# A change to a kernel

A Trainium2 kernel in Tile for eight cores. Each change is traced through the code before it is run; then its result is given, and at the end why.

## The inputs

From the reference program:

~~~python
D_MODEL = 1024
BATCH = 1
SEQ = 256
DEPTH = 2
CHUNK = 64
N_MIXERS = 2
LRU_WIDTH = D_MODEL
LRU_BLOCKS = 8
LRU_BLOCK = LRU_WIDTH // LRU_BLOCKS
CONV_WIDTH = 4
LRU_C = 8.0
FOX_HEADS = 16
FOX_HEAD_DIM = D_MODEL // FOX_HEADS
Q_BLOCK = 2 * CHUNK
D_FF = 7 * D_MODEL // 2
N_EXPERTS = 8
TOP_K = 2
RMS_EPS = 1e-6
N_LRU = (DEPTH + 1) // 2
N_FOX = DEPTH // 2
N_DENSE = (DEPTH + 1) // 2
N_MOE = DEPTH // 2
kernel_name = "hybrid_rglru_fox_moe_trunk"
_drawn_inputs = setup_float32
def setup_float32(seed: int = 0) -> dict:
    key = jax.random.key(0)
    ks = jax.random.split(key, 24)
    f32 = jnp.float32
    nrm = lambda k, shape, s: jax.random.normal(k, shape, f32) * s
    D = D_MODEL
    u = jax.random.uniform(ks[8], (N_LRU, LRU_WIDTH), f32, minval=0.9, maxval=0.999)
    a0 = u ** (1.0 / LRU_C)
    log_lambda = jnp.log(a0) - jnp.log1p(-a0)
    return {
        "x": nrm(ks[0], (BATCH, SEQ, D), 1.0),
        "norm_mix": 1.0 + nrm(ks[1], (DEPTH, D), 0.01),
        "norm_ffn": 1.0 + nrm(ks[2], (DEPTH, D), 0.01),
        "lru_w_in": nrm(ks[3], (N_LRU, D, 2 * LRU_WIDTH), D ** -0.5),
        "lru_conv_w": nrm(ks[4], (N_LRU, CONV_WIDTH, LRU_WIDTH), CONV_WIDTH ** -0.5),
        "lru_conv_b": nrm(ks[5], (N_LRU, LRU_WIDTH), 0.01),
        "lru_w_a": nrm(ks[6], (N_LRU, LRU_BLOCKS, LRU_BLOCK, LRU_BLOCK), LRU_BLOCK ** -0.5),
        "lru_b_a": nrm(ks[7], (N_LRU, LRU_WIDTH), 0.01),
        "lru_w_x": nrm(ks[9], (N_LRU, LRU_BLOCKS, LRU_BLOCK, LRU_BLOCK), LRU_BLOCK ** -0.5),
        "lru_b_x": nrm(ks[10], (N_LRU, LRU_WIDTH), 0.01),
        "lru_log_lambda": log_lambda,
        "lru_w_out": nrm(ks[11], (N_LRU, LRU_WIDTH, D), LRU_WIDTH ** -0.5),
        "fox_w_in": nrm(ks[12], (N_FOX, D, 4 * D + FOX_HEADS), D ** -0.5),
        "fox_b_f": jax.random.uniform(ks[13], (N_FOX, FOX_HEADS), f32, minval=1.0, maxval=6.0),
        "fox_q_gain": 1.0 + nrm(ks[14], (N_FOX, FOX_HEAD_DIM), 0.01),
        "fox_k_gain": 1.0 + nrm(ks[15], (N_FOX, FOX_HEAD_DIM), 0.01),
        "fox_w_out": nrm(ks[16], (N_FOX, D, D), D ** -0.5),
        "ffn_w_gate": nrm(ks[17], (N_DENSE, D, D_FF), D ** -0.5),
        "ffn_w_up": nrm(ks[18], (N_DENSE, D, D_FF), D ** -0.5),
        "ffn_w_down": nrm(ks[19], (N_DENSE, D_FF, D), D_FF ** -0.5),
        "moe_router": nrm(ks[20], (N_MOE, D, N_EXPERTS), D ** -0.5),
        "moe_w_gate": nrm(ks[21], (N_MOE, N_EXPERTS, D, D_FF), D ** -0.5),
        "moe_w_up": nrm(ks[22], (N_MOE, N_EXPERTS, D, D_FF), D ** -0.5),
        "moe_w_down": nrm(ks[23], (N_MOE, N_EXPERTS, D_FF, D), D_FF ** -0.5),
    }
def setup_float32(seed=0):
    import zlib
    import numpy as np
    out = dict(_drawn_inputs(seed))
    spreads = {}
    factors = {'lru_b_a': 8.0, 'lru_b_x': 4.031, 'fox_q_gain': 4.012, 'fox_k_gain': 4.042}
    for name, (base, spread) in spreads.items():
        noise = np.random.default_rng([zlib.crc32(name.encode()), seed]).standard_normal(out[name].shape)
        drawn = base * np.exp(spread * noise) if base else spread * noise
        out[name] = __import__('jax').numpy.asarray(drawn.astype(out[name].dtype))
    for name, factor in factors.items():
        out[name] = (out[name] * factor).astype(out[name].dtype)
    return out
def setup_inputs():
    return {k: jnp.asarray(v).astype(jnp.bfloat16) for k, v in setup_float32(0).items()}
~~~

## The kernel

This version passes the check below. Parts that the changes do not touch are left out, as marked.

~~~python
from concourse import mybir
from concourse.masks import make_identity
import concourse.bass as bass
import concourse.dve_ops as dve_ops
BF = mybir.dt.bfloat16
F32 = mybir.dt.float32
HF = mybir.dt.float16
ACTF = mybir.ActivationFunctionType
ALU = mybir.AluOpType
AX = mybir.AxisListType
ALLC = ("core_a", "core_b", "hbm")
G = [list(range(8))]
# ... lines 13 to 34 left out
def kernel(tc, ins, outs):
    nc = tc.nc
    S, D, FF, E = 256, 1024, 448, 8
    FT, FP = 4, 112
    bulk_dmas = []
    def bulk(out, in_, depth=4):
        i = nc.sync.dma_start(out=out, in_=in_)
        if len(bulk_dmas) >= depth:
            tc.add_manual_dep(i.ins, bulk_dmas[-depth].ins.name,
                              mybir.DependencyInfo(mybir.DependencyClass.Sync, mybir.DependencyReason.DATA),
                              reason="keep the DMA queue short")
        bulk_dmas.append(i)
# ... lines 47 to 49 left out
    with (
        tc.sbuf_pool(name="const", bufs=1) as cp,
        tc.sbuf_pool(name="moea", bufs=1) as ma,
        tc.psum_pool(name="ps", bufs=8) as pp,
    ):
        fp = early.enter_context(tc.sbuf_pool(name="ffnw", bufs=1))
        wp = early.enter_context(tc.sbuf_pool(name="wts", bufs=1))
        ap0 = early.enter_context(tc.sbuf_pool(name="act", bufs=1))
# ... lines 58 to 61 left out
        NOSYNC = mybir.DependencyInfo(mybir.DependencyClass.NoSync, mybir.DependencyReason.DATA)
        def act(*args, **kw):
            i = nc.scalar.activation(*args, **kw)
            if act_state["pending"] is not None:
                tc.add_manual_dep(i.ins, act_state["pending"].ins.name, NOSYNC, reason="table set")
                act_state["pending"] = None
            act_state["last"] = i
            return i
        def table(name):
            p = nc.scalar.preload_act_table_set(name)
# ... lines 72 to 77 stand in the diff
            @staticmethod
            def tile(shape, dt, name, tag=None):
                n = mybir.dt.size(dt)
                for d in shape[1:]:
                    n *= d
                if n <= 512 or name.endswith("_r") or name == "x0s" or name == "dgc":
                    return ap0.tile(shape, dt, name=name, tag=tag or name)
                if n <= 1056:
                    return p1k.tile(shape, dt, name=name, tag="t1k")
                if n <= 2048:
                    return p2k.tile(shape, dt, name=name, tag="t2k")
                return p4k.tile(shape, dt, name=name, tag="t4k")
        def bank(name, dt=F32, n=512):
            return pp.tile([128, n], dt, name=name, tag="b")
        ident = cp.tile([128, 128], BF, name="ident")
        make_identity(nc, ident[:])
        xt = ap.tile([128, 2, D], BF, name="xt")
        for n in range(2):
            nc.sync.dma_start(out=xt[:, n], in_=ins["x"][0][n * 128 : n * 128 + 128, :])
        pid = nc.sync.partition_id()
        prm = ap0.tile([40, 128], BF, name="prm")
        prm0 = ap0.tile([16, 128], BF, name="prm0")
        nc.vector.memset(prm[:], 0.0)
        prm2 = ap0.tile([4, 128], BF, name="prm2")
        nc.scalar.dma_start(out=prm0[:], in_=ins["norm_mix"][:, :].rearrange("l (k p) -> (l k) p", p=128))
        nc.scalar.dma_start(out=prm[32:36, :], in_=ins["lru_conv_w"][0])
        for r, nm in ((36, "lru_conv_b"), (37, "lru_b_a"), (38, "lru_b_x"), (39, "lru_log_lambda")):
            nc.gpsimd.dma_start(out=prm[r : r + 1, :], in_=ins[nm][:, :])
        nc.gpsimd.dma_start(out=prm[16:18, :], in_=ins["norm_ffn"][:, :])
        w_in = wp.tile([128, 8, 2, 128], BF, name="w_in")
        for j in (1, 0):
            nc.sync.dma_start(
                out=w_in[:, :, j, :],
                in_=ins["lru_w_in"][0][:, bass.ds(pid * 128 + j * D, 128)].rearrange("(k p) c -> p k c", p=128))
        w_a = wp.tile([128, 2, 128], BF, name="w_a")
        nc.sync.dma_start(out=w_a[:, 0, :], in_=ins["lru_w_a"][0, 0])
        nc.sync.dma_start(out=w_a[:, 1, :], in_=ins["lru_w_x"][0, 0])
        wo1 = wp.tile([128, 8, 128], BF, name="wo1")
        for hk in range(2):
            bulk(wo1[:, hk * 4 : hk * 4 + 4], ins["lru_w_out"][0].rearrange("(k p) c -> p k c", p=128)[:, hk * 4 : hk * 4 + 4])
        xs = ap.tile([128, 2, 128], BF, name="xs")
        nc.sync.dma_start(out=xs[:], in_=ins["x"][0][:, bass.ds(pid * 128, 128)].rearrange("(n p) d -> p n d", p=128))
        wfg = fp.tile([128, 8, FF], BF, name="wfg")
        wfu = fp.tile([128, 8, FF], BF, name="wfu")
        for w, nm in ((wfg, "ffn_w_gate"), (wfu, "ffn_w_up")):
            for hk in range(4):
                bulk(w[:, hk * 2 : hk * 2 + 2, :],
                     ins[nm][0].rearrange("(k p) f -> p k f", p=128)[:, hk * 2 : hk * 2 + 2, :])
        wfd = fp.tile([FP, FT, D], BF, name="wfd")
        for hk in range(4):
            bulk(wfd[:, hk, :], ins["ffn_w_down"][0][hk * FP : hk * FP + FP, :])
        nc.sync.dma_start(out=prm2[0:1, :], in_=ins["norm_mix"][1:2, bass.ds(pid * 128, 128)])
        for r, nm in ((1, "fox_q_gain"), (2, "fox_k_gain")):
            for h in range(2):
                nc.gpsimd.dma_start(out=prm2[r : r + 1, h * 64 : h * 64 + 64], in_=ins[nm][:, :])
# ... lines 133 to 165 left out
        one128 = cp.tile([128, 128], BF, name="one128")
        nc.vector.memset(one128[:], 1.0)
        ustr = cp.tile([128, 128], BF, name="ustr")
# ... lines 169 to 171 left out
        iot = cp.tile([128, 512], HF, name="iot")
        nc.gpsimd.iota(iot[:], pattern=[[1, 512]], base=0, channel_multiplier=0, allow_small_or_imprecise_dtypes=True)
        ones1 = ap0.tile([128, 1], F32, name="ones1")
        nc.vector.memset(ones1[:], 1.0)
        identf = ap0.tile([128, 128], F32, name="identf")
        nc.vector.tensor_copy(identf[:], ident[:])
        epst = cp.tile([128, 1], F32, name="epst")
        nc.vector.memset(epst[:], EPS)
        tiny = ap0.tile([128, 1], F32, name="tiny")
        nc.vector.memset(tiny[:], 1e-30)
        WB = 2 * 7168 + 8192
        def load_expert(pool, e, off):
            wg = pool.tile([128, 8, FF], BF, name="wg%d" % e, offset=off)
            wu = pool.tile([128, 8, FF], BF, name="wu%d" % e, offset=off + 7168)
            wd = pool.tile([128, FT, D], BF, name="wd%d" % e, offset=off + 14336)
            nc.gpsimd.memset(wd[0:64, 3, :], 0.0)
            for w, nm in ((wg, "moe_w_gate"), (wu, "moe_w_up")):
                for hk in range(4):
                    bulk(w[:, hk * 2 : hk * 2 + 2, :],
                         ins[nm][0, e].rearrange("(k p) f -> p k f", p=128)[:, hk * 2 : hk * 2 + 2, :])
            src = ins["moe_w_down"][0, e]
            for hk in range(3):
                bulk(wd[:, hk, :], src[hk * 128 : hk * 128 + 128, :])
            bulk(wd[64:128, 3, :], src[384:448, :])
            return wg, wu, wd
        experts = [load_expert(ma, e, e * WB) for e in range(4)]
        def allgather(name, mine, small=None):
            every = ap.tile([128, 8, S], mine.dtype, name=name)
            shared = [every[:]]
            if small is not None:
                sev = ap.tile([128, 8, 2], F32, name=name + "_ss")
                shared.append(sev[:])
            with tc.collective(replica_groups=G, shared_outs=shared, sems=len(shared)) as cc:
                inc = cc.remote_dma_broadcast_einops(every[:], mine, remote_sem=cc.sems[0], repeat="R p f -> S p R f")
                if small is not None:
                    inc2 = cc.remote_dma_broadcast_einops(sev[:], small, remote_sem=cc.sems[1], repeat="R p f -> S p R f")
                cc.wait_inc(cc.sems[0], inc, acquire=[every[:]])
                if small is not None:
                    cc.wait_inc(cc.sems[1], inc2, acquire=[sev[:]])
            if small is None:
                return every
            return every, sev
        def local_ss(xr, name):
            sq = ap.tile([128, S], F32, name=name + "_sq")
            act(sq[:], xr, ACTF.Square)
            ps = bank(name + "_lss")
            for n in range(2):
                nc.tensor.matmul(ps[:, n : n + 1], lhsT=sq[:, n * 128 : n * 128 + 128], rhs=ones1[:], start=True, stop=True)
# ... lines 220 to 232 stand in the diff
            for n in range(2):
                nc.tensor.matmul(ps[:, n * 128 : n * 128 + 128], lhsT=rb[:, n], rhs=identf[:], start=True, stop=True)
            rs = ap.tile([128, S], F32, name=name + "_rs")
            nc.scalar.copy(rs[:], ps[:, 0:S])
            return rs
        def total(sev, name):
            ss = ap.tile([128, 2], F32, name=name + "_sst")
            nc.vector.tensor_reduce(ss[:], sev[:].rearrange("p r n -> p n r"), AX.X, ALU.add)
            return ss[:]
        def finish(name, ps, resid, residg, g):
            xg = ap.tile([128, S], HF, name=name + "_g")
# ... lines 244 to 250 stand in the diff
            nc.gpsimd.tensor_scalar(o[:], x[:], g, None, ALU.mult)
            return o
        def warm(b, n, src):
            for _ in range(n):
                nc.tensor.matmul(b[:, 0 : src.shape[-1]], lhsT=one128[:], rhs=src, start=True, stop=True)
        ss0 = ap.tile([128, 2], F32, name="ss0")
# ... lines 257 to 267 stand in the diff
            for kk in range(4):
                k = hk * 4 + kk
                for n in range(2):
                    nc.tensor.transpose(tp[:, kk * S + n * 128 : kk * S + n * 128 + 128], xt[:, n, k * 128 : k * 128 + 128], ident[:])
# ... lines 272 to 278 stand in the diff
        nc.vector.tensor_copy(pv[:], pps[:, 0:40])
        g_ffn0, g_ffn1 = pv[:, 16:17], pv[:, 17:18]
        dgc = ap.tile([128, 4, 128], BF, name="dgc")
        for j in range(4):
# ... lines 283 to 287 left out
        act(sp[:, 3:4], sp[:, 2:3], ACTF.Exp)
        act(sp[:, 4:5], sp[:, 3:4], ACTF.Ln, bias=1.0)
        table("exp_and_others")
        nc.vector.tensor_tensor(sp[:, 5:6], sp[:, 1:2], sp[:, 4:5], ALU.add)
        nsp4, psp4 = sp[:, 6:7], sp[:, 7:8]
        nc.vector.tensor_scalar(nsp4, sp[:, 5:6], -4.0, None, ALU.mult)
        nc.vector.tensor_scalar(psp4, sp[:, 5:6], 4.0, None, ALU.mult)
# ... lines 295 to 312 stand in the diff
        for j in range(2):
            nc.tensor.matmul(gp[:, j * S : j * S + S], lhsT=w_a[:, j, :], rhs=xcb[:], start=True, stop=True)
        y2 = ap.tile([128, S], F32, name="y2")
        nc.vector.tensor_tensor(y2[:], yy[:], yy[:], ALU.mult)
        nc.vector.tensor_scalar(y2[:], y2[:], 0.044715, 1.0, ALU.mult, ALU.add)
        nc.vector.tensor_tensor(y2[:], y2[:], yy[:], ALU.mult)
        th = ap.tile([128, 2, S], F32, name="th")
        for j in range(2):
            act(th[:, j], gp[:, j * S : j * S + S], ACTF.Tanh, bias=hb[:, j : j + 1], scale=0.5)
        tl = ap.tile([128, S], F32, name="tl")
        act(tl[:], th[:, 0], ACTF.Tanh, bias=psp4, scale=psp4)
        aa = ap.tile([128, S], F32, name="aa")
        act(aa[:], th[:, 0], ACTF.Exp, bias=nsp4, scale=nsp4)
        gy = ap.tile([128, S], F32, name="gy")
        act(gy[:], y2[:], ACTF.Tanh, scale=0.7978845608028654)
        table(LNEXP)
        gx = ap.tile([128, S], F32, name="gx")
        nc.vector.scalar_tensor_tensor(gx[:], th[:, 1], 1.0, xcb[:], ALU.add, ALU.mult)
        lv = ap.tile([128, S], F32, name="lv")
        nc.vector.tensor_tensor(lv[:], aa[:], aa[:], ALU.mult)
        nc.vector.scalar_tensor_tensor(lv[:], lv[:], 1.0, tl[:], ALU.add, ALU.mult)
        l1 = ap.tile([128, S], F32, name="l1")
        act(l1[:], lv[:], ACTF.Ln, bias=tiny[:])
        ml = ap.tile([128, S], F32, name="ml")
        act(ml[:], l1[:], ACTF.Exp, scale=0.5)
# ... lines 338 to 343 stand in the diff
        nc.vector.tensor_tensor(g1[:], hs[:], gy[:], ALU.mult)
        tps = bank("tps", BF, 1024)
        for n in range(2):
            nc.tensor.transpose(tps[:, n * 128 : n * 128 + 128], xs[:, n, :], ident[:])
        x0s = ap.tile([128, S], F32, name="x0s")
        nc.scalar.copy(x0s[:], tps[:, 0:S])
        x0g = scaled(x0s, g_ffn0, "x0g")
        pps = bank("pps", BF, 1024)
        nc.tensor.transpose(pps[:, 0:3], prm2[0:3], ident[0:3, 0:3])
        pv2 = ap.tile([128, 4], F32, name="pv2")
        nc.scalar.copy(pv2[:, 0:3], pps[:, 0:3])
        g_mix1 = pv2[:, 0:1]
        qg = ap.tile([128, 1], F32, name="qg")
        nc.gpsimd.tensor_scalar(qg[:], pv2[:, 1:2], 0.125, None, ALU.mult)
# ... lines 358 to 364 stand in the diff
        x1b, x1q, x1s = out_proj("x1", wo1, g1a, x0s, x0g, g_ffn0, g1[:])
# ... lines 366 to 372 stand in the diff
                for jj in range(2):
                    j = hj * 2 + jj
# ... lines 375 to 381 stand in the diff
        rs1b = rs1[0:FP].unsqueeze(1).broadcast_to([FP, 2, S])
        for hj in range(2):
            z = ap.tile([FP, 2, S], F32, name="z", tag="z%d" % hj)
            nc.vector.tensor_tensor(z[:], gps[hj][0:FP].rearrange("p (j t) -> p j t", j=2), rs1b, ALU.mult)
            sg = ap.tile([FP, 2, S], F32, name="sg", tag="sg%d" % hj)
            act(sg[:], z[:], ACTF.Silu)
            nc.vector.tensor_tensor(sg[:], sg[:], rs1b, ALU.mult)
            nc.vector.tensor_tensor(af[:, hj * 2 : hj * 2 + 2], ups[hj][0:FP].rearrange("p (j t) -> p j t", j=2), sg[:], ALU.mult)
        def rs_partials(name, banks, resid, residg, g):
            snd = ap.tile([128, 8, S], HF, name=name + "_snd")
            for i, b in enumerate(banks):
                dst = snd[:, 2 * i : 2 * i + 2].rearrange("p a t -> p (a t)")
                if i % 2 == 0:
                    nc.vector.tensor_copy(dst, b[:])
                else:
                    nc.scalar.copy(dst, b[:])
            rcv = ap.tile([128, 8, S], HF, name=name + "_rcv")
            with tc.collective(replica_groups=G, shared_outs=[rcv[:]], sems=1) as cc:
                (r,) = cc.sems
# ... lines 401 to 407 stand in the diff
        dbanks = [bank("fd") for _ in range(4)]
        for hj in range(2):
            for i, b in enumerate(dbanks):
                for a in range(2):
                    dt = 2 * i + a
                    for j in (2 * hj, 2 * hj + 1):
                        nc.tensor.matmul(b[:, a * S : a * S + S], lhsT=wfd[:, j, dt * 128 : dt * 128 + 128], rhs=af[:, j],
                                         start=(j == 0 and a == 0), stop=(j == FT - 1 and a == 1), skip_group_check=True)
        table(LNEXP)
        x2b, x2q, x2s = rs_partials("x2", dbanks, x1s, x1g, g_mix1)
        x2a, x2e = allgather("x2a", x2b[:], x2q[:])
        wrf = ap0.tile([128, E], F32, name="wrf")
        nc.gpsimd.tensor_scalar(wrf[:], wr[:], g_ffn1, None, ALU.mult)
        qz = ap.tile([128, 2, S], HF, name="qz", tag="qz")
        nc.gpsimd.memset(qz[:], 0.0)
# ... lines 423 to 429 stand in the diff
                                 start=(k == 0), stop=(k == 7))
        kp, qp = bank("kp"), bank("qp")
        for b, j in ((kp, 1), (qp, 0)):
            for k in range(8):
# ... lines 434 to 436 left out
        nc.vector.tensor_scalar(ev[:], ss2, EPS / D, EPS * EPS, ALU.mult, ALU.add)
        evb = ap.tile([128, 2, 128], BF, name="evb")
        nc.vector.tensor_copy(evb[:], ev[:].unsqueeze(2).broadcast_to([128, 2, 128]))
        rt, rb2 = rstd(ss2, "n2")
        fz = ap.tile([128, 2, 2], F32, name="fz")
        for n in range(2):
            nc.vector.scalar_tensor_tensor(fz[:, n], fgp[:, n * 2 : n * 2 + 2], rt[:, n : n + 1], bf2[:], ALU.mult, ALU.add)
# ... lines 444 to 447 left out
        act(fe[:], fa[:], ACTF.Exp)
        fl = ap.tile([128, 4], F32, name="fl")
        act(fl[:], fe[:], ACTF.Ln, bias=1.0)
# ... lines 451 to 457 left out
        nc.gpsimd.tensor_copy(lfb[:, 1], llo[:].unsqueeze(2).broadcast_to([128, 4, 128]))
        nc.vector.tensor_copy(lfb[:, 0], lhi[:].unsqueeze(2).broadcast_to([128, 4, 128]))
        nrm = {}
        for nm, b in (("k", kp), ("q", qp)):
            sq_ = ap.tile([128, S], F32, name=nm + "sq")
            act(sq_[:], b[:, 0:S], ACTF.Square)
            ssb = bank(nm + "ss")
# ... lines 465 to 469 left out
        for nm in ("k", "q"):
            ln_ = ap.tile([128, S], F32, name=nm + "ln")
            act(ln_[:], nrm[nm][:, 0:S], ACTF.Ln)
            rr[nm] = ap.tile([128, S], F32, name=nm + "rr")
            act(rr[nm][:], ln_[:], ACTF.Exp, scale=-0.5)
        table("exp_and_others")
        scb = [bank("sc%d" % qb) for qb in range(2)]
        for qb in range(2):
            for h in range(2):
                nk = (qb + 1) * 128
                o = scb[qb][:, h * S : h * S + nk]
                for n in range(qb + 1):
                    for hl in range(2):
                        nc.tensor.matmul(o[:, n * 128 : nk], lhsT=lfb[:, hl, n * 2 + h, :], rhs=ucum[:, n, n * 128 : nk],
                                         start=(h == 0 and n == 0 and hl == 0), stop=False, skip_group_check=True)
                nc.tensor.matmul(o[:, qb * 128 : nk], lhsT=ident[:], rhs=cmask[:], start=False, stop=False, skip_group_check=True)
        kn = ap.tile([128, S], HF, name="kn")
        nc.vector.scalar_tensor_tensor(kn[:], kp[:, 0:S], pv2[:, 2:3], rr["k"][:], ALU.mult, ALU.mult)
# ... lines 488 to 498 stand in the diff
                nc.tensor.matmul(vf[:, n * 128 : n * 128 + 128], lhsT=x2a[:, k, n * 128 : n * 128 + 128], rhs=wvf[:, k, 0:128],
                                 start=(k == 0), stop=(k == 7))
        rs2 = spread(rb2, "n2")
# ... lines 502 to 507 stand in the diff
        dg = ap.tile([128, 2, 2, 128], HF, name="dg")
        for qb in range(2):
            nk = (qb + 1) * 128
            scv = scb[qb][:].rearrange("p (h k) -> p h k", h=2)[:, :, 0:nk]
# ... lines 512 to 528 stand in the diff
        ptp = [bank("ptp0"), bank("ptp1")]
        slots = [(0, 0, 0), (0, 1, 0), (1, 0, 0), (1, 0, 1), (1, 1, 0), (1, 1, 1)]
        for i, (qb, h, kb) in enumerate(slots):
            b = ptp[0] if i < 2 else ptp[1]
            ii = i if i < 2 else i - 2
# ... lines 534 to 540 stand in the diff
            for c, (i, (_, h, kb)) in enumerate(mm):
                nc.tensor.matmul(oT[:, qb * 128 : qb * 128 + 128], lhsT=vz[:, kb, h, :], rhs=pT[:, i], start=(c == 0), stop=(c == len(mm) - 1))
        og = ap.tile([128, S], HF, name="og")
        nc.vector.scalar_tensor_tensor(og[:], gth[:], 1.0, oT[:, 0:S], ALU.add, ALU.mult)
# ... lines 545 to 594 stand in the diff
        nc.vector.tensor_tensor(M12[:].rearrange("p n s e -> p (n s) e"), iot[:, 0:8].unsqueeze(1).broadcast_to([128, 4, 8]),
                                i8f[:].rearrange("p n s -> p (n s)").unsqueeze(2).broadcast_to([128, 4, 8]), ALU.is_equal)
        M = cp.tile([128, 2, 8], BF, name="M")
        nc.vector.tensor_tensor(M[:], M12[:, :, 0], M12[:, :, 1], ALU.add)
        rps = mbk[5]
# ... lines 600 to 604 left out
        rk = cp.tile([128, 3, 8], F32, name="rk")
        nc.vector.tensor_copy(rk[:].rearrange("p a b -> p (a b)"), rps[:, 0:24])
        no = cp.tile([128, 2, 8], F32, name="no")
        nc.vector.tensor_scalar(no[:, 0], rk[:, 2], 1.0, None, ALU.max)
# ... lines 609 to 638 stand in the diff
        early.close()
        with tc.sbuf_pool(name="moeb", bufs=1, reuse_waits="tile") as mb:
            experts += [load_expert(mb, e, (e - 4) * WB) for e in range(4, 8)]
            ypk = ma.tile([128, 8, 768], BF, name="ypk", offset=0)
# ... lines 643 to 646 left out
            def onehot(e):
                Pe = cp.tile([128, 2, S], BF, name="Pe", tag="Pe%d" % (e % 2))
                for n in range(2):
                    o, i = Pe[:, n], iot[:, 0:S]
                    if e >= 2:
                        o, i = o.shape_from_register(s1["v"][e]), i.shape_from_register(s1["v"][e])
                    nc.vector.tensor_scalar(o, i, rkp[:, n, e : e + 1], rt3[:, n : n + 1], ALU.is_equal, ALU.mult)
                Pes[e] = Pe
            def gather(e, part):
                if part == 0:
                    hgs[e] = cp.tile([128, 8, S], BF, name="hg", tag="hg%d" % (e % 2))
                hg = hgs[e]
                for i in (2 * part, 2 * part + 1):
                    b = mbk[i % 2]
                    for kk in range(2):
                        k = 2 * i + kk
                        for n in range(2):
                            nc.tensor.matmul(b[:, kk * S : kk * S + S].shape_from_register(s1["t"][e]), lhsT=x3a[:, k, n, :],
                                             rhs=Pes[e][:, n, :].shape_from_register(s1["t"][e]), start=(n == 0), stop=(n == 1))
                    dst = hg[:, 2 * i : 2 * i + 2]
                    if i % 2 == 0:
                        nc.vector.tensor_copy(dst.shape_from_register(s2["v"][e]), two_d(b[:]).shape_from_register(s2["v"][e]))
                    else:
                        act(dst.shape_from_register(s2["s"][e]), two_d(b[:]).shape_from_register(s2["s"][e]), ACTF.Copy)
            FO = (0, 128, 256, 320)
            def gate_up(e, hj):
                wg, wu, _ = experts[e]
                if hj == 0:
                    ams[e] = cp.tile([128, FT, S], BF, name="am", tag="am%d" % (e % 2))
                am = ams[e]
                gpt, upt = mbk[2 + hj * 2], mbk[3 + hj * 2]
                for dst, w in ((gpt, wg), (upt, wu)):
                    for jj in range(2):
                        f0 = FO[hj * 2 + jj]
                        for k in range(8):
                            nc.tensor.matmul(dst[:, jj * S : jj * S + S].shape_from_register(s1["t"][e]), lhsT=w[:, k, f0 : f0 + 128],
                                             rhs=hgs[e][:, k, :].shape_from_register(s1["t"][e]), start=(k == 0), stop=(k == 7))
                sg = cp.tile([128, 2, S], BF, name="msg", tag="msg%d" % hj)
                act(sg[:].shape_from_register(s2["s"][e]), two_d(gpt[:]).shape_from_register(s2["s"][e]), ACTF.Silu)
                for jj in range(2):
                    nc.vector.custom_op(dve_ops.TENSOR_MUL_SAT, out=am[:, hj * 2 + jj].shape_from_register(s1["v"][e]),
                                        in0=upt[:, jj * S : jj * S + S].shape_from_register(s1["v"][e]),
                                        in1=sg[:, jj].shape_from_register(s1["v"][e]), s0=BIG, s1=-BIG)
            offs = {}
            def down(e, part):
                wd = experts[e][2]
# ... lines 693 to 699 stand in the diff
                            nc.tensor.matmul(b[:, a * S : a * S + S].shape_from_register(s1["t"][e]), lhsT=wd[:, j, dt * 128 : dt * 128 + 128],
                                             rhs=ams[e][:, j, :].shape_from_register(s1["t"][e]), start=(j == 0), stop=(j == FT - 1))
                    src = two_d(b[:])
                    if i % 2 == 0:
                        nc.vector.tensor_copy(ypk[:, 2 * i : 2 * i + 2, bass.ds(offs[e][0], S)], src)
                    else:
                        nc.scalar.copy(ypk[:, 2 * i : 2 * i + 2, bass.ds(offs[e][1], S)], src)
            CT = cp.tile([128, 2, 512], BF, name="CT")
            ct2 = cp.tile([128, 512], BF, name="ct2")
            C = cp.tile([128, 4, S], BF, name="C")
            def combine_weights():
                nc.vector.tensor_tensor(dv[:], m8[:, :, 1], m8[:, :, 0], ALU.subtract)
                nc.vector.tensor_tensor(dv[:], dv[:], rt3[:], ALU.mult)
                act(th2[:], dv[:], ACTF.Exp)
                table("silu_and_others")
                t21 = cp.tile([128, 2], F32, name="t21")
                nc.vector.tensor_scalar(t21[:], th2[:], 1.0, None, ALU.add)
                w12 = cp.tile([128, 2, 2], F32, name="w12")
                nc.vector.reciprocal(w12[:, :, 0], t21[:])
                nc.vector.tensor_tensor(w12[:, :, 1], w12[:, :, 0], th2[:], ALU.mult)
                sl = cp.tile([128, 2, 8], F32, name="sl")
                nc.vector.tensor_tensor(sl[:], rk[:, 0:2], no[:, 1:2].broadcast_to([128, 2, 8]), ALU.add)
                slm = cp.tile([128, 2, 2, 8], F32, name="slm")
                nc.vector.tensor_tensor(slm[:], M12[:], sl[:].unsqueeze(2).broadcast_to([128, 2, 2, 8]), ALU.mult)
                s12 = cp.tile([128, 2, 2], F32, name="s12")
                nc.vector.tensor_reduce(s12[:], slm[:], AX.X, ALU.add)
                for n in range(2):
                    nc.gpsimd.tensor_scalar(CT[:, n], iot[:], s12[:, n, 0:1], w12[:, n, 0:1], ALU.is_equal, ALU.mult)
                    nc.gpsimd.tensor_scalar(ct2[:], iot[:], s12[:, n, 1:2], w12[:, n, 1:2], ALU.is_equal, ALU.mult)
                    nc.gpsimd.tensor_tensor(CT[:, n], CT[:, n], ct2[:], ALU.add)
            def combine_matrix():
                for i in range(2):
                    b = mbk[i]
# ... lines 733 to 736 left out
                                             start=True, stop=True)
                    dst = C[:, 2 * i : 2 * i + 2].rearrange("p a b -> p (a b)")
                    if i == 0:
# ... lines 740 to 760 stand in the diff
                if e > 0:
                    down(e - 1, 0)
                if e < 7:
# ... lines 764 to 772 left out
            down(7, 1)
            rcv = ma.tile([128, 8, 512], BF, name="rcv", offset=WB)
            with tc.collective(replica_groups=G, shared_outs=[rcv[:]], sems=1) as cc:
# ... lines 776 to 782 stand in the diff
                                     start=(r == 0), stop=(r == 7))
            tsb = cp.tile([128, 4, 128], BF, name="tsb", tag="msg0")
            nc.vector.tensor_copy(tsb[:, 0:2].rearrange("p a d -> p (a d)"), tsp[:, 0:256])
            nc.scalar.copy(tsb[:, 2:4].rearrange("p a d -> p (a d)"), tsp[:, 256:512])
            for n in range(2):
                for sb in range(4):
                    nc.tensor.matmul(fps[:, n * 128 : n * 128 + 128], lhsT=C[:, sb, n * 128 : n * 128 + 128], rhs=tsb[:, sb, :],
                                     start=(sb == 0), stop=(sb == 3))
            yo = cp.tile([128, 2, 128], BF, name="yo")
            for n in range(2):
                nc.vector.tensor_tensor(yo[:, n], fps[:, n * 128 : n * 128 + 128], x3t[:, n], ALU.add)
            ya = [ma.tile([128, 8, 128], BF, name="ya%d" % n, offset=2 * WB + n * 2048) for n in range(2)]
            with tc.collective(replica_groups=G, shared_outs=[ya[0][:], ya[1][:]], sems=2) as cc:
                incs = [cc.remote_dma_broadcast_einops(ya[n][:], yo[:, n], remote_sem=cc.sems[n], repeat="R p d -> S p R d") for n in range(2)]
                for n in range(2):
                    cc.wait_inc(cc.sems[n], incs[n], acquire=[ya[n][:]])
            nc.sync.dma_start(out=outs[0][0][0:128, :], in_=ya[0][:].rearrange("p r d -> p (r d)"))
            nc.scalar.dma_start(out=outs[0][0][128:256, :], in_=ya[1][:].rearrange("p r d -> p (r d)"))
~~~

## The check

Each version is built for the chip and then run in the instruction-level simulator with its race detector on. The run must end, and the outputs must be finite and agree with the reference within bounds. A version can fail by a data race, a semaphore race, a deadlock, NaN or inf, wrong values, a read of memory that it has not written, or a refusal by the build. The simulator fills memory that was never written with NaN and refuses most reads of bytes that still belong to an earlier tile. Tile gives a tile its slot at its first write; tiles of one tag take their slots in the order in which the code first writes them, while other ready work may be reordered; a deadlock over slots is found when the kernel is built.

## Change 1, to the kernel above

~~~diff
--- before.py
+++ after.py
@@ -72,6 +72,8 @@
             if act_state["last"] is not None:
                 tc.add_manual_dep(p.ins, act_state["last"].ins.name, NOSYNC, reason="table set")
             act_state["pending"] = p
+        def order(first, second):
+            tc.add_manual_dep(second.ins, first.ins.name, NOSYNC, reason="order on one engine")
         LNEXP = "natural_log_exp_and_others"
         table(LNEXP)
         class ap:
@@ -220,13 +222,15 @@
             o = ap.tile([128, 2], F32, name=name + "_lso")
             nc.vector.tensor_copy(o[:], ps[:, 0:2])
             return o
-        def rstd(ss, name):
+        def rstd(ss, name, after=None):
             rt = ap.tile([128, 2], F32, name=name + "_rt")
             ln = ap.tile([128, 2], F32, name=name + "_lnt")
             act(ln[:], ss, ACTF.Ln, bias=epst[:], scale=1.0 / D)
             act(rt[:], ln[:], ACTF.Exp, scale=-0.5)
             rb = ap.tile([128, 2, 128], F32, name=name + "_rb")
-            nc.vector.tensor_copy(rb[:], rt[:].unsqueeze(2).broadcast_to([128, 2, 128]))
+            i = nc.vector.tensor_copy(rb[:], rt[:].unsqueeze(2).broadcast_to([128, 2, 128]))
+            if after is not None:
+                order(after, i)
             return rt, rb
         def spread(rb, name):
             ps = bank(name + "_rsp")
@@ -244,7 +248,7 @@
             nc.vector.scalar_tensor_tensor(xg[:], ps, g, residg[:], ALU.mult, ALU.add)
             xr = ap.tile([128, S], F32, name=name + "_r")
             nc.vector.tensor_tensor(xr[:], ps, resid[:], ALU.add)
-            warm(bank(name + "_wm"), 5, xg[:])
+            warm(bank(name + "_wm"), 6, xg[:])
             return xg, local_ss(xr[:], name), xr
         def scaled(x, g, name):
             o = ap.tile([128, S], F32, name=name + "_r")
@@ -257,11 +261,10 @@
         for n in range(2):
             junk = p2k.tile([128, D], BF, name="junk", tag="t2k")
             act(junk[:], xt[:, n], ACTF.Square, accum_out=ss0[:, n : n + 1])
-        rt0, rb0 = rstd(ss0[:], "n0")
         pps = bank("pps", BF, 1024)
         nc.tensor.transpose(pps[:, 0:16], prm0[:], ident[0:16, 0:16])
         gm = ap.tile([128, 16], F32, name="gm")
-        nc.vector.tensor_copy(gm[:], pps[:, 0:16])
+        gm_i = nc.vector.tensor_copy(gm[:], pps[:, 0:16])
         xT = ap.tile([128, 8, S], HF, name="xT")
         for hk in range(2):
             tp = bank("tp", BF, 1024)
@@ -272,7 +275,10 @@
             src = tp[:].rearrange("p (k t) -> p k t", k=4)
             for kk in range(4):
                 k = hk * 4 + kk
-                nc.vector.tensor_scalar(xT[:, k], src[:, kk], gm[:, k : k + 1], None, ALU.mult)
+                xT_i = nc.vector.tensor_scalar(xT[:, k], src[:, kk], gm[:, k : k + 1], None, ALU.mult)
+                if k == 4:
+                    x4_i = xT_i
+        rt0, rb0 = rstd(ss0[:], "n0", after=x4_i)
         pps = bank("pps", BF, 1024)
         nc.tensor.transpose(pps[:, 0:40], prm[:], ident[0:40, 0:40])
         pv = cp.tile([128, 40], F32, name="pv")
@@ -295,18 +301,18 @@
         hb = ap.tile([128, 2], F32, name="hb")
         nc.vector.tensor_scalar(hb[:], pv[:, 37:39], 0.5, None, ALU.mult)
         rs0 = spread(rb0, "n0")
-        yx = bank("yx")
+        yx = [bank("yb"), bank("xb")]
         for j in (1, 0):
             for k in range(8):
-                nc.tensor.matmul(yx[:, j * S : j * S + S], lhsT=w_in[:, k, j, :], rhs=xT[:, k], start=(k == 0), stop=(k == 7))
+                nc.tensor.matmul(yx[j][:, 0:S], lhsT=w_in[:, k, j, :], rhs=xT[:, k], start=(k == 0), stop=(k == 7))
         xpad = ap.tile([128, S + 4], HF, name="xpad", tag="xpad")
         nc.vector.memset(xpad[:, 0:4], 0.0)
-        nc.vector.tensor_tensor(xpad[:, 4:], yx[:, S:], rs0[:], ALU.mult)
+        nc.vector.tensor_tensor(xpad[:, 4:], yx[1][:, 0:S], rs0[:], ALU.mult)
         xcp = bank("xcp")
         for j in range(4):
             nc.tensor.matmul(xcp[:, 0:S], lhsT=dgc[:, j], rhs=xpad[:, 1 + j : 1 + j + S], start=(j == 0), stop=(j == 3))
         yy = ap.tile([128, S], F32, name="yy")
-        nc.vector.tensor_tensor(yy[:], yx[:, 0:S], rs0[:], ALU.mult)
+        nc.vector.tensor_tensor(yy[:], yx[0][:, 0:S], rs0[:], ALU.mult)
         xcb = ap.tile([128, S], HF, name="xcb")
         act(xcb[:], xcp[:, 0:S], ACTF.Identity, bias=pv[:, 36:37])
         gp = bank("gp")
@@ -338,6 +344,9 @@
         nc.vector.scalar_tensor_tensor(gy[:], gy[:], 1.0, yy[:], ALU.add, ALU.mult)
         bb = ap.tile([128, S], F32, name="bb")
         nc.vector.scalar_tensor_tensor(bb[:], ml[:], 0.25, gx[:], ALU.mult, ALU.mult)
+        wb = bank("wb")
+        for _ in range(2):
+            nc.tensor.matmul(wb[:, 0:S], lhsT=identf[:], rhs=bb[:], start=True, stop=True)
         hs = ap.tile([128, S], F32, name="hs")
         nc.vector.tensor_tensor_scan(hs[:], aa[:], bb[:], 0.0, ALU.mult, ALU.add)
         g1 = ap.tile([128, S], HF, name="g1")
@@ -358,7 +367,7 @@
         g1a = allgather("g1a", g1[:])
         def out_proj(name, w, acts, resid, residg, g, src):
             ps = bank(name + "_ps")
-            warm(ps, 12, src)
+            warm(ps, 14, src)
             for k in range(8):
                 nc.tensor.matmul(ps[:, 0:S], lhsT=w[:, k, :], rhs=acts[:, k], start=(k == 0), stop=(k == 7))
             return finish(name, ps[:, 0:S], resid, residg, g)
@@ -366,7 +375,7 @@
         x1a, x1e = allgather("x1a", x1b[:], x1q[:])
         x1g = scaled(x1s, g_mix1, "x1mg")
         gps, ups = [bank("fg") for _ in range(2)], [bank("fu") for _ in range(2)]
-        warm(gps[0], 6, x1b[:])
+        warm(gps[0], 15, x1b[:])
         rt1, rb1 = rstd(total(x1e, "n1"), "n1")
         for hj in range(2):
             for dst, w in ((gps[hj], wfg), (ups[hj], wfu)):
@@ -375,7 +384,7 @@
                     for k in range(8):
                         nc.tensor.matmul(dst[0:FP, jj * S : jj * S + S], lhsT=w[:, k, j * FP : j * FP + FP], rhs=x1a[:, k],
                                          start=(k == 0), stop=(k == 7))
-                if hj == 0 and w is wfg:
+                if hj == 0 and w is wfu:
                     rs1 = spread(rb1, "n1")
                     table("silu_and_others")
         af = ap.tile([FP, FT, S], HF, name="af")
@@ -401,7 +410,7 @@
                 inc = cc.remote_dma_broadcast_einops(rcv[:], snd[:], remote_sem=r, rearrange="R p S f -> S p R f")
                 cc.wait_inc(r, inc, acquire=[rcv[:]])
             ps = bank(name + "_sum")
-            warm(ps, 10, snd[:, 7])
+            warm(ps, 24, snd[:, 7])
             for k in range(8):
                 nc.tensor.matmul(ps[:, 0:S], lhsT=ident[:], rhs=rcv[:, k], start=(k == 0), stop=(k == 7))
             return finish(name, ps[:, 0:S], resid, residg, g)
@@ -423,7 +432,7 @@
         vz = ap.tile([128, 2, 2, 128], HF, name="vz", tag="vz")
         nc.gpsimd.memset(vz[:], 0.0)
         fgp = bank("fgp")
-        warm(fgp, 6, x2b[:])
+        warm(fgp, 10, x2b[:])
         for n in range(2):
             for k in range(8):
                 nc.tensor.matmul(fgp[:, n * 2 : n * 2 + 2], lhsT=x2a[:, k, n * 128 : n * 128 + 128], rhs=wvf[:, k, 128:130],
@@ -488,11 +497,6 @@
         for h in range(2):
             r = slice(h * 64, h * 64 + 64)
             nc.vector.scalar_tensor_tensor(qz[r, h], qp[r, 0:S], qg[r], rr["q"][r], ALU.mult, ALU.mult)
-        for qb in range(2):
-            for h in range(2):
-                nk = (qb + 1) * 128
-                nc.tensor.matmul(scb[qb][:, h * S : h * S + nk], lhsT=qz[:, h, qb * 128 : qb * 128 + 128], rhs=kn[:, 0:nk],
-                                 start=False, stop=(h == 1), skip_group_check=True)
         vf = bank("vf")
         for n in range(2):
             for k in range(8):
@@ -502,6 +506,17 @@
         gT = bank("gT")
         for k in range(8):
             nc.tensor.matmul(gT[:, 0:S], lhsT=wqkg[:, k, 2, :], rhs=x2a[:, k], start=(k == 0), stop=(k == 7))
+        for qb in range(2):
+            for h in range(2):
+                nk = (qb + 1) * 128
+                nc.tensor.matmul(scb[qb][:, h * S : h * S + nk], lhsT=qz[:, h, qb * 128 : qb * 128 + 128], rhs=kn[:, 0:nk],
+                                 start=False, stop=(h == 1), skip_group_check=True)
+        for n in range(2):
+            for h in range(2):
+                nc.vector.tensor_scalar(vz[:, n, h, h * 64 : h * 64 + 64], vf[:, n * 128 + h * 64 : n * 128 + h * 64 + 64],
+                                        rt[:, n : n + 1], 0.5, ALU.mult, ALU.mult)
+        gs = ap.tile([128, S], F32, name="gs")
+        nc.vector.tensor_tensor(gs[:], gT[:, 0:S], rs2[:], ALU.mult)
         pr = ap.tile([128, 2, 2, S], HF, name="pr")
         mx = ap.tile([128, 2, 2], F32, name="mx")
         sm = ap.tile([128, 2, 2], F32, name="sm")
@@ -512,17 +527,11 @@
             nc.vector.tensor_reduce(mx[:, qb], scv, AX.X, ALU.max, negate=True)
             for h in range(2):
                 act(pr[:, qb, h, 0:nk], scv[:, h], ACTF.Exp, bias=mx[:, qb, h : h + 1], accum_out=sm[:, qb, h : h + 1])
-        for n in range(2):
-            for h in range(2):
-                nc.vector.tensor_scalar(vz[:, n, h, h * 64 : h * 64 + 64], vf[:, n * 128 + h * 64 : n * 128 + h * 64 + 64],
-                                        rt[:, n : n + 1], 0.5, ALU.mult, ALU.mult)
         for qb in range(2):
             rsm = ap.tile([128, 2], F32, name="rsm", tag="rsm%d" % qb)
             nc.vector.reciprocal(rsm[:], sm[:, qb])
             for h in range(2):
                 nc.vector.tensor_scalar(dg[:, qb, h], ident[:], rsm[:, h : h + 1], None, ALU.mult)
-        gs = ap.tile([128, S], F32, name="gs")
-        nc.vector.tensor_tensor(gs[:], gT[:, 0:S], rs2[:], ALU.mult)
         gth = ap.tile([128, S], F32, name="gth")
         act(gth[:], gs[:], ACTF.Tanh, scale=0.5)
         pT = ap.tile([128, 6, 128], HF, name="pT")
@@ -534,7 +543,7 @@
             nc.tensor.matmul(b[:, ii * 128 : ii * 128 + 128], lhsT=pr[:, qb, h, kb * 128 : kb * 128 + 128], rhs=dg[:, qb, h], start=True, stop=True)
         nc.vector.tensor_copy(pT[:, 0:2].rearrange("p a b -> p (a b)"), ptp[0][:, 0:256])
         nc.vector.tensor_copy(pT[:, 2:4].rearrange("p a b -> p (a b)"), ptp[1][:, 0:256])
-        nc.scalar.copy(pT[:, 4:6].rearrange("p a b -> p (a b)"), ptp[1][:, 256:512])
+        act(pT[:, 4:6].rearrange("p a b -> p (a b)"), ptp[1][:, 256:512], ACTF.Copy)
         oT = bank("oT")
         for qb in range(2):
             mm = [(i, s) for i, s in enumerate(slots) if s[0] == qb]
@@ -545,50 +554,51 @@
         table(LNEXP)
         oga = allgather("oga", og[:])
         psT = bank("psT")
-        warm(psT, 12, og[:])
+        warm(psT, 18, og[:])
         for k in range(8):
             nc.tensor.matmul(psT[:, 0:S], lhsT=wo2[:, k, :], rhs=oga[:, k], start=(k == 0), stop=(k == 7))
         x3T = ap.tile([128, S], F32, name="x3T")
         nc.vector.tensor_tensor(x3T[:], psT[:, 0:S], x2s[:], ALU.add)
         sq3 = ap.tile([128, S], F32, name="sq3")
         act(sq3[:], x3T[:], ACTF.Square)
-        lps, pst = bank("lps"), bank("pst")
+        lps, pst, sps = bank("lps"), bank("pst"), bank("sps")
         for n in range(2):
             t = slice(n * 128, n * 128 + 128)
-            nc.tensor.matmul(lps[:, n * 16 : n * 16 + 8], lhsT=x3T[:, t], rhs=wrf[:], start=True, stop=True)
+            nc.tensor.matmul(lps[:, n * 8 : n * 8 + 8], lhsT=x3T[:, t], rhs=wrf[:], start=True, stop=True)
+        for n in range(2):
+            nc.tensor.transpose(pst[:, n * 128 : n * 128 + 128], x3T[:, n * 128 : n * 128 + 128], identf[:])
         for n in range(2):
             t = slice(n * 128, n * 128 + 128)
-            nc.tensor.matmul(lps[:, n * 16 + 8 : n * 16 + 9], lhsT=sq3[:, t], rhs=ones1[:], start=True, stop=True)
-        lsm = ap0.tile([128, 2, 9], F32, name="lsm")
-        nc.vector.tensor_copy(lsm[:], lps[:, 0:32].rearrange("p (n c) -> p n c", n=2)[:, :, 0:9])
-        for n in range(2):
-            nc.tensor.transpose(pst[:, n * 128 : n * 128 + 128], x3T[:, n * 128 : n * 128 + 128], identf[:])
+            nc.tensor.matmul(sps[:, n : n + 1], lhsT=sq3[:, t], rhs=ones1[:], start=True, stop=True)
+        lsm = ap0.tile([128, 2, 8], F32, name="lsm")
+        nc.vector.tensor_copy(lsm[:].rearrange("p n e -> p (n e)"), lps[:, 0:16])
         pstv = pst[:, 0:S].rearrange("p (n d) -> p n d", n=2)
         x3g = ap0.tile([128, 2, 128], BF, name="x3g")
         nc.vector.tensor_tensor(x3g[:], pstv, gbc[:].unsqueeze(1).broadcast_to([128, 2, 128]), ALU.mult)
+        ssm = ap0.tile([128, 2], F32, name="ssm")
+        nc.vector.tensor_copy(ssm[:], sps[:, 0:2])
         x3t = cp.tile([128, 2, 128], F32, name="x3t")
         nc.scalar.copy(x3t[:], pstv)
         x3a = cp.tile([128, 8, 2, 128], BF, name="x3a")
-        l3a = cp.tile([128, 8, 2, 9], F32, name="l3a")
-        with tc.collective(replica_groups=G, shared_outs=[l3a[:], x3a[:]], sems=2) as cc:
+        l3a = cp.tile([128, 8, 2, 8], F32, name="l3a")
+        s3a = cp.tile([128, 8, 2], F32, name="s3a")
+        with tc.collective(replica_groups=G, shared_outs=[l3a[:], s3a[:], x3a[:]], sems=3) as cc:
             inc = cc.remote_dma_broadcast_einops(l3a[:], lsm[:], remote_sem=cc.sems[0], repeat="R p n c -> S p R n c")
-            inc2 = cc.remote_dma_broadcast_einops(x3a[:], x3g[:], remote_sem=cc.sems[1], repeat="R p n d -> S p R n d")
+            inc2 = cc.remote_dma_broadcast_einops(s3a[:], ssm[:], remote_sem=cc.sems[1], repeat="R p n -> S p R n")
+            inc3 = cc.remote_dma_broadcast_einops(x3a[:], x3g[:], remote_sem=cc.sems[2], repeat="R p n d -> S p R n d")
             cc.wait_inc(cc.sems[0], inc, acquire=[l3a[:]])
-            cc.wait_inc(cc.sems[1], inc2, acquire=[x3a[:]])
+            cc.wait_inc(cc.sems[1], inc2, acquire=[s3a[:]])
+            cc.wait_inc(cc.sems[2], inc3, acquire=[x3a[:]])
         mbk = [bank("mb%d" % i) for i in range(8)]
-        for i in (6, 7):
+        for i in (2, 3, 6, 7):
             nc.tensor.matmul(mbk[i][:], lhsT=ident[:], rhs=iot[:], start=True, stop=True)
-        lgs = cp.tile([128, 2, 9], F32, name="lgs")
+        lgs = cp.tile([128, 2, 8], F32, name="lgs")
         nc.vector.tensor_reduce(lgs[:], l3a[:].rearrange("p r n c -> p n c r"), AX.X, ALU.add)
         m8 = cp.tile([128, 2, 8], F32, name="m8")
         i8 = cp.tile([128, 2, 8], mybir.dt.uint32, name="i8")
         for n in range(2):
             nc.vector.max(m8[:, n], lgs[:, n, 0:8])
             nc.vector.max_index(i8[:, n], m8[:, n], lgs[:, n, 0:8])
-        lnt3 = cp.tile([128, 2], F32, name="lnt3")
-        act(lnt3[:], lgs[:, :, 8], ACTF.Ln, bias=epst[:], scale=1.0 / D)
-        rt3 = cp.tile([128, 2], F32, name="rt3")
-        act(rt3[:], lnt3[:], ACTF.Exp, scale=-0.5)
         i8f = cp.tile([128, 2, 2], F32, name="i8f")
         nc.vector.tensor_copy(i8f[:], i8[:, :, 0:2])
         M12 = cp.tile([128, 2, 2, 8], F32, name="M12")
@@ -609,30 +619,42 @@
         incl = cp.tile([128, 8], F32, name="incl")
         nc.vector.tensor_tensor_scan(incl[:], one128[:, 0:8], rk[:, 2], 0.0, ALU.mult, ALU.add)
         nc.vector.tensor_tensor(no[:, 1], incl[:], rk[:, 2], ALU.subtract)
-        noi = cp.tile([1, 16], mybir.dt.int32, name="noi")
-        nc.vector.tensor_copy(noi[:], no[0:1].rearrange("p a b -> p (a b)"))
+        noi = cp.tile([1, 20], mybir.dt.int32, name="noi")
+        for c, v in ((16, 1), (17, S), (18, 2)):
+            nc.gpsimd.memset(noi[:, c : c + 1], v)
+        nc.vector.tensor_copy(noi[:, 0:16], no[0:1].rearrange("p a b -> p (a b)"))
         rkp = cp.tile([128, 2, 8], F32, name="rkp")
         nc.vector.scalar_tensor_tensor(rkp[:], rk[:, 0:2], 1000.0, M[:], ALU.add, ALU.mult)
         nc.vector.tensor_scalar(rkp[:], rkp[:], -1000.0, None, ALU.add)
+        ss3 = cp.tile([128, 2], F32, name="ss3")
+        nc.vector.tensor_reduce(ss3[:], s3a[:].rearrange("p r n -> p n r"), AX.X, ALU.add)
+        lnt3 = cp.tile([128, 2], F32, name="lnt3")
+        act(lnt3[:], ss3[:], ACTF.Ln, bias=epst[:], scale=1.0 / D)
+        rt3 = cp.tile([128, 2], F32, name="rt3")
+        act(rt3[:], lnt3[:], ACTF.Exp, scale=-0.5)
         dv = cp.tile([128, 2], F32, name="dv")
         th2 = cp.tile([128, 2], F32, name="th2")
         engs = {"t": nc.tensor, "v": nc.vector, "s": nc.scalar}
         raw = {}
         def load_regs(key):
             eng = engs[key]
-            n = 8 if key == "t" else 16
-            raw[key] = [eng.alloc_register("r%s%d" % (key, i)) for i in range(n)]
-            eng.load(raw[key], noi[0:1, 0:n])
+            raw[key] = [eng.alloc_register("r%s%d" % (key, i)) for i in range(19)]
+            eng.load(raw[key], noi[0:1, 0:19])
         s1, s2 = {"t": {}, "v": {}}, {"v": {}, "s": {}}
-        def set_shapes(key, e):
-            eng = engs[key]
-            v = eng.snap(raw[key][e], min_val=1, max_val=256)
+        def set_shapes(key, quad):
+            eng, rg = engs[key], raw[key]
+            one, half, pair = rg[16], rg[17], rg[18]
+            es = range(quad * 4, quad * 4 + 4)
+            out = []
+            if key != "t":
+                for e in es:
+                    s2[key][e] = eng.shape_register(8 + e)
+                out.append(eng.move_shape([s2[key][e] for e in es], [[(one, rg[e]), (half, pair), (one, one), (one, one)] for e in es]))
             if key != "s":
-                s1[key][e] = eng.shape_register(e)
-                eng.move_shape([s1[key][e]], [[(1, v)]])
-            if key != "t":
-                s2[key][e] = eng.shape_register(8 + e)
-                eng.move_shape([s2[key][e]], [[(1, v), (S, 2)]])
+                for e in es:
+                    s1[key][e] = eng.shape_register(e)
+                out.append(eng.move_shape([s1[key][e] for e in es], [[(one, rg[e]), (one, one), (one, one), (one, one)] for e in es]))
+            return out
         def offset(key, e):
             return engs[key].snap(raw[key][8 + e], min_val=0, max_val=512)
         load_regs("t")
@@ -693,7 +715,7 @@
                 if part == 0:
                     offs[e] = (offset("v", e), offset("s", e))
                 for i in (2 * part, 2 * part + 1):
-                    b = mbk[6 + i % 2]
+                    b = mbk[6 + i % 2] if e < 7 or i < 2 else mbk[i]
                     for a in range(2):
                         dt = 2 * i + a
                         for j in range(FT):
@@ -740,21 +762,17 @@
                         nc.vector.tensor_copy(dst, b[:])
                     else:
                         nc.scalar.copy(dst, b[:])
-            def shapes(e):
-                for key in ("t", "v", "s"):
-                    set_shapes(key, e)
             onehot(0)
             load_regs("v")
             load_regs("s")
-            shapes(0)
+            for quad in range(2):
+                for key in ("t", "v", "s"):
+                    set_shapes(key, quad)
             gather(0, 0)
             gather(0, 1)
             onehot(1)
-            shapes(1)
             combine_weights()
             for e in range(8):
-                if e < 6:
-                    shapes(e + 2)
                 if e < 7:
                     gather(e + 1, 0)
                 gate_up(e, 0)
@@ -776,7 +794,7 @@
                 inc = cc.remote_dma_broadcast_einops(rcv[:], ypk[:, :, 0:512], remote_sem=cc.sems[0], rearrange="R p S f -> S p R f")
                 cc.wait_inc(cc.sems[0], inc, acquire=[rcv[:]])
             tsp, fps = mbk[0], mbk[1]
-            warm(fps, 8, ypk[:, 7, 0:S])
+            warm(fps, 32, ypk[:, 7, 0:S])
             for sb in range(4):
                 for r in range(8):
                     nc.tensor.matmul(tsp[:, sb * 128 : sb * 128 + 128], lhsT=rcv[:, r, sb * 128 : sb * 128 + 128], rhs=ident[:],
~~~

### Trace

1. Hunks, in the diff's order.
 - `order()` is added: a NoSync edge.
 - `rstd` gains `after`, placed on the `rb` copy.
 - Warm counts rise in `finish`, `out_proj`, the FFN, `rs_partials`, `fgp`, `psT` and `fps`.
 - `rstd(ss0)` moves below the `xT` loop.
 - `yx` becomes two banks.
 - A new bank `wb` takes two matmuls of `bb`.
 - `rs1 = spread(...)` moves to after `ups[0]`.
 - The q·k matmuls move behind `vf`, `rs2` and `gT`; the `vz` and `gs` operations move up.
 - The last `pT` copy goes through `act`.
 - The router splits: `lps` 16 columns, new `sps`, `lsm` [128,2,8], new `ssm` and `s3a`, three semaphores, pre-writes of `mbk[2]` and `mbk[3]`, `rt3` moved.
 - `noi` grows to 20 columns, 19 registers are loaded per engine, and shapes are moved four at a time.
 - `down(7,1)` uses `mbk[2]` and `mbk[3]`; all shapes are set before the loop.

2. Can the new edge close a cycle? In the `xT` loop k = hk*4+kk, so `x4_i` is bound at hk=1, kk=0. The `rb` copy waits for it. That `xT` operation reads `tp` and `gm`, which come from `xt`, `ident` and `prm0`, none of them from `rt0` or `rb0`. `n0_rb` is 1024 bytes, tag t1k; `xT` is 4096 bytes, tag t4k; `gm` is 64 bytes with its own tag. `spread(rb0)` is still printed later. Both ends are on VectorE, which suits a NoSync edge. The edge points one way only.

3. Does `rstd` now meet the wrong activation set? Its Ln and Exp stand after `table(LNEXP)` and before the `sp` Exp and Ln, which precede `table("exp_and_others")`. The set that the Trainium skill (ScalarE: Activation LUTs) lists as holding both exp and ln is still the one in force.

4. The `yx` split. With j=1 first, `xb` is first written, then `yb`; readers are `yx[1][:, 0:S]` into `xpad` and `yx[0][:, 0:S]` into `yy`. Index 1 was columns S: before, so the halves match. Live banks around there are the `spread` bank, `xb`, `yb`, `xcp`, then `gp`: five of eight, each with a reader that needs no later bank.

5. `wb`: lhsT `identf` [128,128] F32, rhs `bb` [128,256] F32, output 256 fp32 columns, 1 KiB of a bank. `bb` is fully written one line above. Nobody reads `wb`, so its slot is freed after the second matmul. Both matmuls are on TensorE into one bank, in queue order.

6. Warm counts. Each call writes with `start=True` a bank whose real group then begins with `start=(k == 0)`; PSUM page of the Trainium skill: `first_mm` clears the bits and overwrites. Sources `x1b`, `x2b`, `og`, `snd[:, 7]` and `ypk[:, 7, 0:S]` are written earlier. For `ypk` row 7, part 1 of `down` at i=3 writes rows 6 and 7 for every expert, with offset 0 at e=0. Only the repetition number differs.

7. `rs1` moved. First-write order is `gps[0]`, `ups[0]`, the n1 `spread` bank, `gps[1]`, `ups[1]`; no more than five are live beside older ones. `rs1b` is formed after the loop. `table("silu_and_others")` is still before the Silu activations, and `rstd` n1 is printed before it. Nothing is used early.

8. The attention move. Is the open group in `scb` damaged meanwhile? `lfb` matmuls open `sc0` and `sc1` with one start at h=0, n=0, hl=0. Then `vf`, the n2 `spread` bank and `gT` are written, other banks. The q·k matmuls follow with `start=False`, so bits in `sc0` and `sc1` stay as left and they add. `kp` and `qp` are read by `kn` and `qz` before. Live: `sc0`, `sc1`, `vf`, `rsp`, `gT`, five. `vz` needs `vf` and `rt`; `gs` needs `gT` and `rs2`, both printed above. On t1k the order becomes `gs` then `dg` then `gth`, instead of `dg`, `gs`, `gth`: `gs` needs nothing from `dg`, and releasing `rs2` now comes sooner. The pool's `bufs` is left out, yet the set of tiles held is no larger.

9. Router. `lps` columns 0–7 and 8–15, each a single-shot matmul; the second start clears bits but not data. `lsm` copies columns 0–15. `sps` columns 0 and 1 are written, then `ssm` copies 0:2. All are VectorE reads of PSUM, legal. Collective: `lsm`→`l3a`, `ssm`→`s3a`, `x3g`→`x3a` on sems 0, 1, 2, one increment source each, each waited with its own `acquire`. `lgs` is [128,2,8] from `p n c r`, matching; `ss3` reduces `s3a` over r to [128,2]. `rt3` is first used, as printed, by `onehot`, `dv`. Column 8 of `lgs` has no printed reader left.

10. `noi`: GpSimd memsets columns 16, 17, 18 with 1, 256, 2; VectorE fills 0–15. The load takes 0:19, so unwritten column 19 is not read. Memset to int32 in SBUF is legal. Whether a 19-register load, or this register count, fits the builder is not shown; the Trainium skill does not say.

11. Shapes. Old `[(1, v), (S, 2)]`; new `(one, rg[e]), (half, pair)` = (1,count),(256,2), then (1,1) twice. Old `[(1, v)]`; new (1,count) and three (1,1). For quad 0 es=0..3, quad 1 es=4..7; register ids e and 8+e, the same sixteen. Key "t" has no `s2`, key "s" no `s1`, both guarded. Count is `max(rk,1)`, at least 1. First use is `gather(0, 0)`, after both quads; `onehot(0)` and `onehot(1)` take the e<2 path. The registers are not rewritten after loading, so the bypassed `snap` loses only its range.

12. `down(7,1)`: i=2 gives `mbk[2]`, i=3 `mbk[3]`. Question: does the full `two_d(b[:])` copy read columns never written? Matmuls fill only count columns per half. The loop `for i in (2, 3, 6, 7)` writes all 512 columns of those banks first, so the tail holds iota or old gate values, finite. With e=7 the tail lands beyond offset+count = 512, while the collective sends `ypk[:, :, 0:512]`. Gate data of e=7 in banks 2 and 3 is read by Silu and the multiply before `ams[7]` exists, and these matmuls need `ams[7]`. For e<7, banks 6 and 7 remain.

13. `mbk` slots: eight tiles, eight slots; older banks `psT`, `lps`, `pst`, `sps` all have readers ahead that need no `mbk`. No `bank()` call is printed afterwards. Const growth is tens of bytes.

14. Forecast: nothing printed leads to a failure. The riskiest new access is the full-width copy out of `mbk[2]` and `mbk[3]` at e=7, closed by the enlarged pre-write loop. Remaining doubt is the builder's acceptance of the 19-register load and raw registers in `move_shape`.

Verdict before the run: it passes the check (chance of passing: 82 in 100).

### Result

The version passed the check.

## Why change 1 passed

A near version read memory that it had not written, or went out of bounds:

~~~text
concourse.bass_interp.WorkerFailure: Worker process crashed during simulation: 1 (exit code 1), 2 (exit code 1), 3 (exit code 1), 4 (exit code 1), 5 (exit code 1), 6 (exit code 1), 7 (exit code 1), 8 (exit code 1)
Worker 1 raised RuntimeError: Attempt to read data for psum tensor mb2_981 (id: 47) accessed memory that's potentially conflicting with
- tp_309 (line 93, id: 3)
- fg_491 (line 93, id: 17)
- vf_832 (line 93, 
~~~

From that version to this one:

~~~diff
--- before.py
+++ after.py
@@ -591,5 +591,5 @@
             cc.wait_inc(cc.sems[2], inc3, acquire=[x3a[:]])
         mbk = [bank("mb%d" % i) for i in range(8)]
-        for i in (6, 7):
+        for i in (2, 3, 6, 7):
             nc.tensor.matmul(mbk[i][:], lhsT=ident[:], rhs=iot[:], start=True, stop=True)
         lgs = cp.tile([128, 2, 8], F32, name="lgs")
~~~

The easiest place to break is `b = mbk[6 + i % 2] if e < 7 or i < 2 else mbk[i]`. For e = 7, i = 2 and 3, the output goes to `mbk[2]` and `mbk[3]`. The `down` matmuls write only count columns of each 256-column half, through `shape_from_register`. The copy into `ypk` reads `two_d(b[:])` without a shape register, so it reads the whole bank. `gate_up` writes those two banks through the same count-limited shapes.

`for i in (2, 3, 6, 7)` closes this: its matmul fills all 512 columns of `mbk[i][:]` before any of that.

The near version had `(6, 7)` there, the only line that differs. Its message names psum tensor `mb2_981` as read where bytes potentially conflict with `tp_309`, `fg_491` and `vf_832`, earlier tiles. The message as printed does not name the reader; the only printed read of `mbk[2]` without a shape register is the i = 2 copy in `down(7,1)`, and the kernel before the change, which passes, had `(6, 7)` and no such copy. The rule, from the check and the message, is that most reads of bytes still belonging to an earlier tile are refused, and this one was.

The tail's values are harmless in the output. Expert 7's offset plus its true count is 512, and the collective sends `ypk[:, :, 0:512]`. What the near version would do on a chip is not run.

The trace in hindsight. Step 12 decided it: it asked whether the full-width copy reads unwritten columns and closed that with the enlarged loop.

False steps:
- Step 6, "Each call writes with `start=True` a bank whose real group then begins": the `finish` warm writes `bank(name + "_wm")`, which no printed group uses. The `fps` group begins with `start=(sb == 0)`.
- Step 8, "the set of tiles held is no larger": the q·k matmuls that read `qz`, 1024 bytes on t1k, now stand after `rs2`, so `qz` is still held when `rs2`, also on t1k, is first written; before, they stood ahead of it.
- Step 9, "one increment source each": one broadcast call per semaphore, but eight senders add 2 each, 16 in all.
- Step 12, "old gate values" and "Gate data of e=7 in banks 2 and 3": `mbk[2]` holds gate output, `mbk[3]` up output, read by the multiply.

The pass settles the doubts of steps 10 and 14: the build took 19-register loads and raw registers in `move_shape`. Step 8 left the pool's `bufs` open; `two_d` in step 12 is left out too.

To carry over. When a result moves to another PSUM bank and is written under a register-held shape but copied out whole, check that the tile now used has had every copied column written under its own name.
